# A change to a kernel

A Trainium2 kernel in Tile. Each change is traced through the code before it is run; then its result is given, and at the end why.

## The inputs

From the reference program:

~~~python
D_MODEL = 1024
BATCH = 1
SEQ = 512
DEPTH = 2
N_EVEN = (DEPTH + 1) // 2
N_ODD = DEPTH // 2
NSA_HEADS = 8
HEAD_DIM = 64
KV_GROUPS = 2
HEADS_PER_GROUP = NSA_HEADS // KV_GROUPS
N_BRANCH = 3
CMP_BLOCK = 32
CMP_STRIDE = 16
CMP_HIDDEN = 128
SEL_BLOCK = 64
SEL_TOPK = 8
WINDOW = 512
Q_BLOCK = 128
FORCE_BONUS = 1e4
NEG = -1e30
POOL_WIDTH = D_MODEL // 2
POOL_WINDOWS = (2, 4, 8, 16)
POOL_GROUPS = len(POOL_WINDOWS)
POOL_GROUP_DIM = POOL_WIDTH // POOL_GROUPS
NSA_WIDTH = NSA_HEADS * HEAD_DIM
KV_WIDTH = KV_GROUPS * HEAD_DIM
GATE_WIDTH = NSA_HEADS * N_BRANCH
IN_WIDTH = NSA_WIDTH + N_BRANCH * 2 * KV_WIDTH + GATE_WIDTH + POOL_WIDTH
MIX_WIDTH = NSA_WIDTH + POOL_WIDTH
CONV_WIDTH = 31
FFN_HIDDEN = -(-8 * D_MODEL // (3 * 256)) * 256
kernel_name = "hybrid_nsa_pool_conformer_swiglu"
_drawn_inputs = setup_inputs
def setup_inputs(seed: int = 0) -> dict:
    key = jax.random.key(seed)
    keys = iter(jax.random.split(key, 32))
    def nrm(shape, scale):
        return jax.random.normal(next(keys), shape, jnp.float32) * scale
    def gain(shape):
        return 1.0 + nrm(shape, 0.05)
    dh = HEAD_DIM
    return {
        "x": nrm((BATCH, SEQ, D_MODEL), 1.0),
        "mix_norm": gain((DEPTH, D_MODEL)),
        "ffn_norm": gain((DEPTH, D_MODEL)),
        "nsa_w_in": nrm((N_EVEN, D_MODEL, IN_WIDTH), D_MODEL ** -0.5),
        "cmp_pos_k": nrm((N_EVEN, CMP_BLOCK, dh), 0.1),
        "cmp_pos_v": nrm((N_EVEN, CMP_BLOCK, dh), 0.1),
        "cmp_k_w1": nrm((N_EVEN, CMP_BLOCK * dh, CMP_HIDDEN), (CMP_BLOCK * dh) ** -0.5),
        "cmp_k_w2": nrm((N_EVEN, CMP_HIDDEN, dh), CMP_HIDDEN ** -0.5),
        "cmp_v_w1": nrm((N_EVEN, CMP_BLOCK * dh, CMP_HIDDEN), (CMP_BLOCK * dh) ** -0.5),
        "cmp_v_w2": nrm((N_EVEN, CMP_HIDDEN, dh), CMP_HIDDEN ** -0.5),
        "pool_w": nrm((N_EVEN, POOL_GROUPS, POOL_GROUP_DIM, POOL_GROUP_DIM), POOL_GROUP_DIM ** -0.5),
        "pool_scale": gain((N_EVEN, POOL_WIDTH)),
        "mix_w_out": nrm((N_EVEN, MIX_WIDTH, D_MODEL), MIX_WIDTH ** -0.5),
        "conv_w_pw1": nrm((N_ODD, D_MODEL, 2 * D_MODEL), D_MODEL ** -0.5),
        "conv_b_pw1": nrm((N_ODD, 2 * D_MODEL), 0.02),
        "conv_w_dw": nrm((N_ODD, CONV_WIDTH, D_MODEL), CONV_WIDTH ** -0.5),
        "conv_b_dw": nrm((N_ODD, D_MODEL), 0.02),
        "conv_ln_g": gain((N_ODD, D_MODEL)),
        "conv_ln_b": nrm((N_ODD, D_MODEL), 0.02),
        "conv_w_pw2": nrm((N_ODD, D_MODEL, D_MODEL), D_MODEL ** -0.5),
        "conv_b_pw2": nrm((N_ODD, D_MODEL), 0.02),
        "ffn_w_gate": nrm((DEPTH, D_MODEL, FFN_HIDDEN), D_MODEL ** -0.5),
        "ffn_w_up": nrm((DEPTH, D_MODEL, FFN_HIDDEN), D_MODEL ** -0.5),
        "ffn_w_down": nrm((DEPTH, FFN_HIDDEN, D_MODEL), FFN_HIDDEN ** -0.5),
        "final_norm": gain((D_MODEL,)),
    }
def setup_inputs(seed=0):
    import zlib
    import numpy as np
    out = dict(_drawn_inputs(seed))
    spreads = {}
    factors = {'cmp_pos_k': 25.488,
     'conv_b_pw1': 5.523,
     'conv_b_dw': 3.191,
     'conv_ln_b': 6.6,
     'conv_b_pw2': 4.08}
    for name, (base, spread) in spreads.items():
        noise = np.random.default_rng([zlib.crc32(name.encode()), seed]).standard_normal(out[name].shape)
        drawn = base * np.exp(spread * noise) if base else spread * noise
        out[name] = __import__('jax').numpy.asarray(drawn.astype(out[name].dtype))
    for name, factor in factors.items():
        out[name] = (out[name] * factor).astype(out[name].dtype)
    return out
~~~

## The kernel

This version passes the check below. Parts that the changes do not touch are left out, as marked.

~~~python
from contextlib import ExitStack
import numpy as np
import concourse.bass as bass
from concourse import mybir
F32 = mybir.dt.float32
F32R = mybir.dt.float32r
AF = mybir.ActivationFunctionType
ALU = mybir.AluOpType
PSUM = bass.MemoryType.PSUM
P = 128
T = 512
D = 1024
KT = D // P
TB = T // P
NH = 8
DH = 64
NC = 31
FH = 2816
FT = FH // P
FCH = (8, 8, 6)
CW = 31
UW = D
POOLW = (2, 4, 8, 16)
ALL = slice(0, T)
HALF = (slice(0, T // 2), slice(T // 2, T))
C_ID = 0
C_ONE = 128
C_HALF = 256
C_ATT = 260
C_M = 0
C_MC = 512
C_SL = 640
C_VM = 896
C_CNT = 1024
C_Q = 1088
C_RM = 1092
C_SEL = 1093
NATT = 1349
V_MN = 0
V_FN = 16
V_FIN = 32
V_PS = 40
V_BP1 = 44
V_DW = 60
V_BDW = 308
V_LG = 316
V_LB = 324
V_BP2 = 332
V_PK = 340
V_PV = 356
NVEC = 372
EARLY = 2
LATE = ((6, 0, 8, "A"), (7, 0, 13, "A"), (2, 1, 10, "A"), (3, 1, 10, "A"))
PRB = 7
NDW = 24
LNPUMP = 2
VERB = True
LOG = []
BANKS = {"A": 2, "B": 3, "C": 2, "D": 1}
LAG = 2
def body(tc, I, out, dbg=None):
    nc = tc.nc
    dbg = dbg or {}
    pins = [False]
    wrote, used, rings = {}, {}, {}
    def tile_of(ap):
        return ap.tensor.name
    def ready(ap):
        return wrote.get(tile_of(ap), 0.0)
    class Engine:
        chain = 0.0
        def __init__(self, eng, cost):
            self.eng, self.cost, self.t, self.last = eng, cost, 0.0, None
        def __getattr__(self, name):
            def emit(*args, **kw):
                ins = getattr(self.eng, name)(*args, **kw)
                if pins[0]:
                    tc.keep_in_program_order(ins)
                aps = [a for a in (*args, *kw.values()) if isinstance(a, bass.AP)]
                out = kw.get("out", args[0] if args else None)
                start = max([self.t, used.get(tile_of(out), 0.0) + 0.06] + [ready(a) + 0.06 for a in aps])
                if self.last in [tile_of(a) for a in aps[1:]]:
                    start = max(start, self.t + self.chain)
                self.last = tile_of(out)
                self.t = start + self.cost(out, aps)
                wrote[tile_of(out)] = self.t
                if VERB: LOG.append((self.eng, tile_of(out), start, self.t))
                for a in aps:
                    used[tile_of(a)] = max(used.get(tile_of(a), 0.0), self.t)
                return ins
            return emit
    class Timed:
        def __init__(self, pool, key=None):
            self.pool, self.key = pool, key
        def tile(self, shape, dtype, name, tag=None, bufs=1):
            t = self.pool.tile(shape, dtype, name=name, tag=tag or name, bufs=bufs)
            ring = rings.setdefault((id(self), tag or name), [])
            ring.append(tile_of(t))
            if len(ring) > bufs:
                used[tile_of(t)] = used.get(ring[-1 - bufs], 0.0)
            return t
    def cols(ap):
        n = 1
        for d in ap.shape[1:]:
            n *= d
        return n
    V = Engine(nc.vector, lambda o, aps: 0.1 + cols(o) / 960)
    S = Engine(nc.scalar, lambda o, aps: (0.11 if len(aps) < 3 else 0.2) + cols(o) / 1220)
    G = Engine(nc.gpsimd, lambda o, aps: 0.15 + cols(o) / 476)
    V.chain = G.chain = 0.12
    E = Engine(nc.tensor, lambda o, aps: max(128, cols(o)) * (4 if aps[-1].dtype == F32 else 1) / 2400)
    units = []
    def unit(ap):
        units.append(ap)
        return len(units) - 1
    w_in, w_vg = I["w_in"], I["w_vg"]
# ... lines 117 to 129 left out
    def gu_units(l, c):
        return [(unit(I["w_gu"][l, 0, F0[c] + i]), unit(I["w_gu"][l, 1, F0[c] + i])) for i in range(FCH[c])]
    def dn_units(l, c):
        return [unit(I["w_dn"][l, j][:, F0[c] * P:(F0[c] + FCH[c]) * P]) for j in range(KT)]
    u_f0 = [(gu_units(0, c), dn_units(0, c)) for c in range(len(FCH))]
    u_p1 = [(unit(I["w_p1"][i]), unit(I["w_p1"][KT + i])) for i in range(KT)]
    u_p2, u_g = [], []
    for _ in range(2):
        u_p2.append([unit(I["w_p2"][j]) for j in range(KT)])
        u_g.append(gu_units(1, 0))
    u_f1 = [(gu_units(1, c) if c else u_g, dn_units(1, c)) for c in range(len(FCH))]
    u_last = dn_units(1, len(FCH) - 1)
    with tc.tile_pool(name="cn", bufs=1) as cn, tc.tile_pool(name="wp", bufs=1) as wp, \
            tc.tile_pool(name="xp", bufs=1) as xp, tc.tile_pool(name="ps", bufs=1, space=PSUM) as pp:
        cn, wp, xp, pp = (Timed(v) for v in (cn, wp, xp, pp))
        con = cn.tile([P, C_ATT], F32, name="con")
        vec = cn.tile([P, NVEC], F32, name="vec")
        x = [xp.tile([P, T], F32, name=f"x{j}") for j in range(KT)]
        ident = con[:, C_ID:C_ID + P]
        ones = con[:, C_ONE:C_ONE + P]
        raws, prepped = {}, {}
        st = {"load": 0, "prep": 0}
        def load_to(n):
            while st["load"] < min(n, len(units)):
                i = st["load"]
                cols = units[i].shape[1]
                r = wp.tile([P, UW], F32, name=f"raw{i}", tag="raw", bufs=3)
                nc.sync.dma_start(r[:, :cols], units[i])
                raws[i] = r
                st["load"] += 1
        def prep_to(n):
            while st["prep"] < min(n, len(units)):
                i = st["prep"]
                load_to(i + 1)
                cols = units[i].shape[1]
                h = wp.tile([P, UW], F32R, name=f"wh{i}", tag="wh", bufs=3)
                lo = wp.tile([P, UW], F32R, name=f"wl{i}", tag="wl", bufs=3)
                r = raws.pop(i)
                S.activation(h[:, :cols], r[:, :cols], AF.Copy)
                V.tensor_tensor(lo[:, :cols], r[:, :cols], h[:, :cols].bitcast(F32), op=ALU.subtract)
                prepped[i] = (h, lo)
                st["prep"] += 1
        def get(i, ahead=2):
            prep_to(i + ahead)
            load_to(i + ahead + 3)
            return prepped.pop(i)
# ... lines 176 to 182 left out
        aps = ExitStack()
        at = Timed(aps.enter_context(tc.tile_pool(name="at", bufs=1)))
        att = at.tile([P, NATT], F32, name="att")
        nc.sync.dma_start(att, I["con"][:, C_ATT:])
        load_to(3)
        def psum(tag, name, cols=T):
            return pp.tile([P, cols], F32, name=name, tag=tag, bufs=BANKS[tag])
        def mm3(ps, wh, wl, ah, al, first, last):
            E.matmul(ps, wh, ah, start=first, stop=False)
            E.matmul(ps, wh, al, start=False, stop=False)
            E.matmul(ps, wl, ah, start=False, stop=last)
        def linear(ps, w, hs, n=KT, off=0, first=True, last=True):
            wh, wl = w
            for k in range(n):
                c = slice((off + k) * P, (off + k + 1) * P)
                mm3(ps, wh[:, c], wl[:, c], hs[k][0], hs[k][1], first and k == 0, last and k == n - 1)
        def hilo(src, name, pool, tag, bufs, cols=T, g=None):
            h = pool.tile([P, cols], F32R, name=name + "h", tag=tag + "h", bufs=bufs)
            lo = pool.tile([P, cols], F32R, name=name + "l", tag=tag + "l", bufs=bufs)
            split(src, h, lo, g)
            return h, lo
        def split(src, h, lo, g=None):
            if g is None:
                S.activation(h, src, AF.Copy)
                V.tensor_tensor(lo, src, h.bitcast(F32), op=ALU.subtract)
            else:
                S.activation(h, src, AF.Copy, scale=g)
                V.scalar_tensor_tensor(lo, src, g, h.bitcast(F32), op0=ALU.mult, op1=ALU.subtract)
        def inv_sqrt(acc, eps, tag, bc, seg=ALL, sp=None, bank="D", fill=lambda t: None):
            n = seg.stop - seg.start
            nb = n // P
            if sp is None:
                sp = psum(bank, "st" + tag, 8)
                for b in range(nb):
                    E.matmul(sp[:, b:b + 1], acc[:, seg][:, b * P:(b + 1) * P], ones[:, 0:1], start=True, stop=True)
            v = xp.tile([P, TB], F32, name="v" + tag, tag="rv", bufs=2)
            V.tensor_scalar(v[:, :nb], sp[:, 0:nb], 1.0 / D, eps, op0=ALU.mult, op1=ALU.add)
            r = xp.tile([P, TB], F32, name="r" + tag, tag="rr", bufs=2)
            G.tensor_tensor(r[:, :nb], v[:, :nb], con[:, C_HALF:C_HALF + nb], op=ALU.pow)
            dg = xp.tile([P, T], F32, name="dg" + tag, tag="sq", bufs=2)
            for b in range(nb):
                V.tensor_scalar(dg[:, b * P:(b + 1) * P], ident, r[:, b:b + 1], None, op0=ALU.mult)
            fill(ready(dg))
            bp = psum(bank, "bp" + tag)
            E.matmul(bp[:, :n], ones, dg[:, :n], start=True, stop=True)
            S.activation(bc[:, seg], bp[:, :n], AF.Copy)
            return r
        def sumsq(tiles, tag, acc, seg=ALL):
            n = seg.stop - seg.start
            for j in range(KT):
                if j == 0:
                    S.activation(acc[:, seg], tiles[j][:, seg], AF.Square)
                else:
                    sq = xp.tile([P, T], F32, name=f"sq{tag}{j}", tag="sq", bufs=2)
                    S.activation(sq[:, :n], tiles[j][:, seg], AF.Square)
                    V.tensor_tensor(acc[:, seg], acc[:, seg], sq[:, :n], op=ALU.add)
                yield
        class Norm:
            def __init__(self, tag, gcol=None):
                self.tag, self.gcol = tag, gcol
                self.bc = xp.tile([P, T], F32, name="bc" + tag, tag="bc", bufs=1)
                self.acc = xp.tile([P, T], F32, name="acc" + tag, tag="acc", bufs=1)
                if gcol is not None:
                    self.hs = [tuple(xp.tile([P, T], F32R, name=f"xs{tag}{j}{p}", tag="xs" + p, bufs=KT) for p in "hl")
                               for j in range(KT)]
                self.sums = {}
            def add(self, j, seg=ALL):
                if self.gcol is not None:
                    split(x[j][:, seg], *(v[:, seg] for v in self.hs[j]), vec[:, self.gcol + j:self.gcol + j + 1])
                if j == 0:
                    self.sums[seg.start] = sumsq(x, f"{self.tag}{seg.start}", self.acc, seg)
                next(self.sums[seg.start])
            def done(self, seg=ALL, bank="D"):
                self.r = inv_sqrt(self.acc, 1e-6, f"{self.tag}{seg.start}", self.bc, seg, bank=bank)
        def norm_split(gcol, tag):
            nm = Norm(tag, gcol)
            for j in range(KT):
                nm.add(j)
            nm.done()
            return nm
        def gate_up(l, c, fp, us, nm, hid, seg=ALL, after=None, first=None):
            n = seg.stop - seg.start
            hs = [tuple(v[:, seg] for v in h) for h in nm.hs]
            for i in range(FCH[c]):
                t = f"{l}{c}{i}{seg.start}"
                if len(hid) <= i:
                    hid.append(tuple(fp.tile([P, T], F32R, name=f"hd{t}{p}", tag="hd" + p, bufs=8) for p in "hl"))
                g_ps = psum("A", "g" + t, n)
                linear(g_ps, get(us[i][0]), hs)
                if after:
                    after()
                u_ps = psum("B", "u" + t, n)
                linear(u_ps, get(us[i][1]), hs)
                if first and i == 0:
                    first()
                a = fp.tile([P, T], F32, name="a" + t, tag="a", bufs=3)[:, :n]
                bc = nm.bc[:, seg]
                V.tensor_tensor(a, g_ps, bc, op=ALU.mult)
                S.activation(a, a, AF.Silu)
                G.tensor_tensor(a, a, bc, op=ALU.mult)
                V.tensor_tensor(a, u_ps, a, op=ALU.mult)
                split(a, *(v[:, seg] for v in hid[i]))
                if after:
                    after()
        def down(l, c, us, hid, seg=ALL, after=None):
            hs = [tuple(v[:, seg] for v in h) for h in hid]
            for j in range(KT):
                d_ps = psum("C", f"d{l}{c}{j}{seg.start}", seg.stop - seg.start)
                linear(d_ps, get(us[j]), hs, n=FCH[c])
                V.tensor_tensor(x[j][:, seg], d_ps, x[j][:, seg], op=ALU.add)
                if after:
                    after(j)
        def run(gen):
            for _ in gen:
                pass
        def dump(name, ap):
            if name in dbg:
                nc.sync.dma_start(dbg[name], ap)
        nm = norm_split(V_MN, "m0")
        hs, rr, bc = nm.hs, nm.r, nm.bc
        with aps:
            cms = ExitStack()
            cm = Timed(cms.enter_context(tc.tile_pool(name="cm", bufs=1)))
            c2 = cm.tile([P, 8, 66, 2], F32, name="c2", tag="c2")
            for kv, u in enumerate((u_kc, u_vc)):
                ps = psum("A", f"c{kv}")
                linear(ps, get(u), hs)
                for g in range(2):
                    for par in range(2):
                        q0, o0 = g * DH, par * DH
                        src = ps[q0:q0 + DH, :].rearrange("p (m e two) -> p two e m", e=8, two=2)[:, par]
                        sc = bc[q0:q0 + DH, :].rearrange("p (m e two) -> p two e m", e=8, two=2)[:, par]
                        V.tensor_tensor(c2[o0:o0 + DH, :, 1 + 32 * g:33 + 32 * g, kv], src, sc, op=ALU.mult)
                pos = vec[:, V_PK + 16 * kv:V_PK + 16 * kv + 16].rearrange("p (h a) -> p a h", h=2)
                G.tensor_copy(c2[:, :, 0:66:65, kv], pos)
            def cmp_hidden():
                h = cm.tile([P, 8, 66, 2], F32R, name="c2h")
                lo = cm.tile([P, 8, 66, 2], F32R, name="c2l")
# ... lines 321 to 332 left out
                hn = cm.tile([P, T], F32, name="hn")
# ... lines 334 to 339 left out
                ge = cm.tile([P, 2, DH], F32, name="ge")
# ... lines 341 to 343 left out
            def steps(ps, u):
                w = get(u)
                for c in range(4):
                    linear(ps, w, hs[2 * c:2 * c + 2], n=2, off=2 * c, first=c == 0, last=c == 3)
                    yield
            def make_q(pr):
                ps = psum("A", f"q{pr}")
                yield from steps(ps, u_q[pr])
                q = xp.tile([P, T], F32, name=f"qf{pr}", tag="sq", bufs=2)
                V.scalar_tensor_tensor(q, ps, att[:, C_Q + pr:C_Q + pr + 1], bc, op0=ALU.mult, op1=ALU.mult)
                s = at.tile([P, 2, T], F32R, name=f"qs{pr}")
                S.activation(s[0:DH, 0], q[0:DH], AF.Copy)
                S.activation(s[DH:P, 1], q[DH:P], AF.Copy)
                V.tensor_tensor(s[DH:P, 0], q[0:DH], s[0:DH, 0].bitcast(F32), op=ALU.subtract)
                V.tensor_tensor(s[0:DH, 1], q[DH:P], s[DH:P, 1].bitcast(F32), op=ALU.subtract)
                qs[pr] = s
            def make_k(u, br):
                ps = psum("A", f"k{br}")
                linear(ps, get(u), hs)
                k = xp.tile([P, T], F32, name=f"kf{br}", tag="sq", bufs=2)
                V.tensor_tensor(k, ps, bc, op=ALU.mult)
                r = []
                for g in range(2):
                    h = at.tile([P, T], F32R, name=f"kh{br}{g}")
                    lo = at.tile([P, T], F32R, name=f"kl{br}{g}")
# ... lines 369 to 380 left out
            gkh = cm.tile([P, 64], F32R, name="gkh")
            gkl = cm.tile([P, 64], F32R, name="gkl")
# ... lines 383 to 387 left out
            kch = at.tile([P, 64], F32R, name="kch")
            kcl = at.tile([P, 64], F32R, name="kcl")
# ... lines 390 to 392 left out
            for g in range(2):
                rep = ge[:, 1, 32 * g:32 * g + 32].rearrange("p (o n) -> p o n", o=1).to_broadcast([P, 2, 32])
                gvh = cm.tile([P, 2, 32], F32R, name=f"gvh{g}", tag="gvh")
                gvl = cm.tile([P, 2, 32], F32R, name=f"gvl{g}", tag="gvl")
# ... lines 397 to 401 left out
                vm = cm.tile([P, P], F32, name=f"vm{g}", tag="vm")
                V.tensor_tensor(vm[0:DH], vps[0:DH], att[0:DH, C_VM:C_VM + P], op=ALU.mult)
                vch = at.tile([DH, P], F32R, name=f"vch{g}")
                vcl = at.tile([DH, P], F32R, name=f"vcl{g}")
# ... lines 406 to 408 left out
            vh = [at.tile([P, 5, P], F32R, name=f"vh{b}") for b in range(TB)]
            vl = [at.tile([P, 5, P], F32R, name=f"vl{b}") for b in range(TB)]
# ... lines 411 to 413 left out
            gate = at.tile([P, TB, 24], F32, name="gate")
# ... lines 415 to 433 left out
            def vf(v):
                return v.rearrange("p v d -> p (v d)")
            cms.close()
            ips = ExitStack()
            ap = Timed(ips.enter_context(tc.tile_pool(name="ap", bufs=1)))
            o_ps, ct = {}, {}
            def cmp_probs(pr):
# ... lines 441 to 449 left out
                t = ap.tile([P, TB, 2, 32], F32, name=f"ct{pr}", tag="ct", bufs=2)
# ... lines 451 to 454 left out
                m = ap.tile([P, TB, 2], F32, name=f"cm{pr}", tag="cm", bufs=2)
# ... lines 456 to 458 left out
                m2 = ap.tile([P, TB, 2], F32, name=f"cs{pr}", tag="cs", bufs=2)
                V.tensor_reduce(m2, t, axis=mybir.AxisListType.X, op=ALU.add)
                r = ap.tile([P, TB, 2], F32, name=f"cr{pr}", tag="cr", bufs=2)
# ... lines 462 to 466 left out
            def cmp_out(pr):
# ... lines 468 to 472 left out
                ch = ap.tile([P, T], F32R, name=f"ch{pr}", tag="pth", bufs=4)
                cl = ap.tile([P, T], F32R, name=f"cl{pr}", tag="ptl", bufs=4)
# ... lines 475 to 479 left out
            OFF = (0, 128, 384, 768)
            CHUNKS = ((0,), (1, 3), (2,))
            items = [(pr, s, br) for pr in range(4) for s in range(2) for br in (1, 2)]
            probs, parts = {}, {}
            def scores(n, b):
# ... lines 485 to 487 left out
                if n not in probs:
                    probs[n] = (ap.tile([P, 1280], F32, name=f"p{n}", tag="p", bufs=3),
                                ap.tile([P, TB], F32, name=f"mn{n}", tag="mn", bufs=3),
                                ap.tile([P, TB], F32, name=f"sm{n}", tag="sm", bufs=3),
                                ap.tile([P, TB], F32, name=f"rc{n}", tag="rc", bufs=3))
# ... lines 493 to 509 left out
            def turn(n, c):
# ... lines 511 to 518 left out
                h = ap.tile([P, T], F32R, name=f"pth{n}{c}", tag="pth", bufs=4)
                lo = ap.tile([P, T], F32R, name=f"ptl{n}{c}", tag="ptl", bufs=4)
# ... lines 521 to 523 left out
            def values(n, c):
                pr, s, br = items[n]
                v0 = ((br - 1) * 2 + pr // 2) * P + DH * (1 - s)
                h, lo = parts.pop((n, c))
                o = 0
                for kb in CHUNKS[c]:
                    nk = (TB - kb) * P
                    mm3(o_ps[pr][:, kb * P:T], vf(vh[kb])[:, v0:v0 + P], vf(vl[kb])[:, v0:v0 + P],
                        h[:, o:o + nk], lo[:, o:o + nk], False, s == 1 and br == 2 and c == 2)
                    o += nk
            def pair_out(pr):
                if pr == 0:
                    return hilo(o_ps[pr], f"mo{pr}", at, "mo", 1)
                return hilo(o_ps[pr], f"mo{pr}", xp, "xs", KT)
            def pool_branch(i):
# ... lines 539 to 541 left out
                u = ap.tile([P, 16 + T], F32, name=f"pu{i}", tag="s0", bufs=1)
# ... lines 543 to 545 left out
                while sh < w:
                    s = ap.tile([P, 16 + T], F32, name=f"pq{i}{sh}", tag="s1" if sh in (1, 4) else "s2", bufs=1)
# ... lines 548 to 551 left out
                d = ap.tile([P, T], F32, name=f"pd{i}")
                e = ap.tile([P, 16], F32, name=f"pe{i}", tag="pe", bufs=1)
# ... lines 554 to 558 left out
            def pool_out():
                wh, wl = get(u_pool)
                for i in range(4):
                    z_h, z_l = hilo(pd[i], f"pz{i}", xp, "xs", KT)
                    ps = psum("A", f"py{i}")
                    c = slice(i * P, (i + 1) * P)
                    mm3(ps, wh[:, c], wl[:, c], z_h, z_l, True, True)
                    mp.append(hilo(ps, f"mp{i}", xp, "xs", KT, g=vec[:, V_PS + i:V_PS + i + 1]))
                    yield
            def filler():
                for i in range(1, 4):
                    yield from make_q(i)
                    yield from pool_branch(i - 1)
                yield from pool_branch(3)
                yield from pool_out()
# ... lines 574 to 576 left out
            NI = len(items)
            for n in range(NI + LAG):
                m = n - LAG
                for k in range(4):
                    if n < NI:
                        scores(n, 3 - k)
                    if m >= 0:
# ... lines 584 to 587 left out
                        if k > 0:
                            values(m, k - 1)
                    next(fill, None)
                if n % 4 == 0 and 0 < n < NI:
                    cmp_probs(n // 4)
                if m >= 0 and m % 4 == 3:
                    mo.append(pair_out(m // 4))
            run(fill)
            ips.close()
            mixed = mp + mo
            for j in range(KT):
                ps = psum("A", f"op{j}")
                linear(ps, get(u_out[j]), mixed)
                V.tensor_tensor(x[j], ps, x[j], op=ALU.add)
                dump(f"x0_{j}", x[j])
        nm = norm_split(V_FN, "f0")
        dws = ExitStack()
        dwp = Timed(dws.enter_context(tc.tile_pool(name="dw", bufs=1)))
        dw = {}
        def tap(i, k):
            return vec[:, V_DW + i * CW + k:V_DW + i * CW + k + 1]
        def diag(i, k):
            if (i, k) not in dw:
                dw[i, k] = dwp.tile([P, P], F32, name=f"dw{i}_{k}", tag="dw", bufs=NDW)
                S.activation(dw[i, k], ident, AF.Copy, scale=tap(i, k))
            return dw[i, k]
        with tc.tile_pool(name="f0", bufs=1) as fp:
            fp = Timed(fp)
            for c in range(len(FCH)):
                hid = []
                gate_up(0, c, fp, u_f0[c][0], nm, hid)
                if c == len(FCH) - 1:
                    for i, k in [(i, k) for i, _, n, _ in LATE for k in range(n)][:NDW]:
                        diag(i, k)
                    nm = Norm("m1", V_MN + KT)
                    pins[0] = True
                    E.t = V.t = S.t = G.t = max(E.t, V.t, S.t, G.t)
                    down(0, c, u_f0[c][1], hid, after=nm.add)
                else:
                    down(0, c, u_f0[c][1], hid)
        for j in range(KT):
            dump(f"x1_{j}", x[j])
        hs, bc = nm.hs, nm.bc
        fps = ExitStack()
        fp = Timed(fps.enter_context(tc.tile_pool(name="f1", bufs=1)))
        cvs = ExitStack()
        cv = Timed(cvs.enter_context(tc.tile_pool(name="cv", bufs=1)))
        H = T // 2
        z = [cv.tile([P, CW - 1 + T], F32, name=f"z{i}") for i in range(KT)]
        za = [None if i < EARLY else cv.tile([P, T // 2], F32, name=f"za{i}") for i in range(KT)]
        bl = cv.tile([P, T], F32, name="bl")
        mu, ys = {}, {}
        def zc(i, hf):
            return za[i] if za[i] is not None and hf == 0 else z[i][:, CW - 1 + H * hf:CW - 1 + H * hf + H]
        jobs, means = [], []
        count, turns, subs = [0, 0], [0], [False]
        class Conv:
            def __init__(self, i, seg, rank):
                self.i, self.seg, self.rank = i, seg, rank
                self.n, self.t = seg.stop - seg.start, f"{i}_{seg.start}"
                self.left = list(range(CW))
                self.ps = self.acc = None
                self.turn, self.busy, self.tag = 0, False, "C"
                jobs.append(self)
                jobs.sort(key=lambda v: v.rank)
            def src(self, k):
                return z[self.i][:, self.seg.start + k:self.seg.start + k + self.n]
            def tensor(self, n, tag):
                self.busy, self.tag = True, tag
                self.ps = psum(tag, "cp" + self.t, self.n)
                ks = [self.left.pop(0) for _ in range(n)]
                for k in ks:
                    E.matmul(self.ps, diag(self.i, k), self.src(k), start=k == ks[0], stop=k == ks[-1])
                    self.busy = k != ks[-1]
                    yield
            def vector(self):
                k = self.left.pop(0)
                turns[0] += 1
                self.turn = turns[0]
                if self.ps is None:
                    self.ps = psum("C", "cp" + self.t, self.n)
                    V.tensor_scalar(self.ps, self.src(k), tap(self.i, k), None, op0=ALU.mult)
                else:
                    V.scalar_tensor_tensor(self.ps, self.src(k), tap(self.i, k), self.ps, op0=ALU.mult, op1=ALU.add)
            def pool(self):
                k = self.left.pop()
                if self.acc is None:
                    self.acc = cv.tile([P, T], F32, name="cl" + self.t, tag="cl", bufs=2)[:, :self.n]
                    S.activation(self.acc, self.src(k), AF.Identity, scale=tap(self.i, k), bias=vec[:, V_BDW + self.i:V_BDW + self.i + 1])
                    k = self.left.pop()
                pr = cv.tile([P, T], F32, name=f"pr{self.t}{k}", tag="pr", bufs=PRB)[:, :self.n]
                S.activation(pr, self.src(k), AF.Copy, scale=tap(self.i, k))
                G.tensor_tensor(self.acc, self.acc, pr, op=ALU.add)
            def finish(self):
                o = z[self.i][:, CW - 1:] if self.seg == ALL else zc(self.i, self.seg.start // H)
                if self.acc is None:
                    V.tensor_scalar(o, self.ps, vec[:, V_BDW + self.i:V_BDW + self.i + 1], None, op0=ALU.add)
                else:
                    V.tensor_tensor(o, self.ps, self.acc, op=ALU.add)
                jobs.remove(self)
                for hf in range(2):
                    if self.seg in (ALL, HALF[hf]):
                        means.append((self.i, hf))
        def vector_step():
            c = []
            for j in jobs:
# ... lines 694 to 699 left out
                elif j.ps is not None or sum(o.ps is not None and o.tag == "C" for o in jobs) < 2:
                    c.append(j)
            if not c:
                return False
            min((j for j in c[:2] if j.rank == c[0].rank), key=lambda v: v.turn).vector()
            return True
        def pool_step():
            for j in jobs:
                if ready(z[j.i]) > G.t + 0.2 or len(j.left) < 1 + (j.ps is None) + (j.acc is None):
                    continue
                if j.acc is None and sum(o.acc is not None for o in jobs) >= 2:
                    continue
                j.pool()
                return True
            return False
        def feed(until):
            while jobs and min(V.t, G.t) < until:
                e, step = (V, vector_step) if V.t <= G.t else (G, pool_step)
                if not step():
                    e.t += 0.1
        def flush(force=False):
            for i, hf in list(means):
                if (force or ready(zc(i, hf)) <= E.t) and (hf == 0 or subs[0]):
                    means.remove((i, hf))
                    if hf not in mu:
                        mu[hf] = psum("D", f"mu{hf}", H)
                    E.matmul(mu[hf], ones, zc(i, hf), start=count[hf] == 0, stop=count[hf] == KT - 1)
                    count[hf] += 1
        def bursts():
            for i, hf, n, tag in LATE:
                for j in jobs:
                    if (j.i, j.seg) == (i, HALF[hf]) and j.ps is None and len(j.left) > n:
                        yield from j.tensor(n, tag)
        def fill(until):
            while E.t < until:
                if next(burst, 1):
                    break
                flush()
                feed(E.t)
        def layer_norm(hf, fill=lambda t: None):
            seg = HALF[hf]
            sp = psum("B", f"sln{hf}", 8)
            for i in range(KT):
                zi = zc(i, hf)
                V.scalar_tensor_tensor(zi, mu[hf], -1.0 / D, zi, op0=ALU.mult, op1=ALU.add)
                sq = cv.tile([P, H], F32, name=f"lsq{hf}{i}", tag="lsq", bufs=3)
                S.activation(sq, zi, AF.Square)
                fill(ready(sq))
                for b in range(H // P):
                    E.matmul(sp[:, 4 * b:4 * b + 1], sq[:, b * P:(b + 1) * P], ones[:, 0:1],
                             start=i == 0 and b == 0, stop=i == KT - 1 and b == H // P - 1)
                yield
            subs[0] = True
            inv_sqrt(None, 1e-5, f"ln{hf}", bl, seg, sp[:, 0:8:4], "B", fill)
            for i in range(KT):
                zi = zc(i, hf)
                V.tensor_tensor(zi, zi, bl[:, seg], op=ALU.mult)
                S.activation(zi, zi, AF.Silu, scale=vec[:, V_LG + i:V_LG + i + 1], bias=vec[:, V_LB + i:V_LB + i + 1])
                h = cv.tile([P, H], F32R, name=f"ysh{hf}{i}", tag="ysh", bufs=KT)
                lo = cv.tile([P, H], F32R, name=f"ysl{hf}{i}", tag="ysl", bufs=KT)
                ys[hf, i] = (h, lo)
                S.activation(h, zi, AF.Copy)
                if i:
                    g, (h, lo) = zc(i - 1, hf), ys[hf, i - 1]
                    V.tensor_tensor(lo, g, h.bitcast(F32), op=ALU.subtract)
                yield
            h, lo = ys[hf, KT - 1]
            V.tensor_tensor(lo, zc(KT - 1, hf), h.bitcast(F32), op=ALU.subtract)
        for i in range(KT):
            a_ps = psum("A", f"pa{i}")
            linear(a_ps, get(u_p1[i][0], 3), hs)
            if i == 0:
                nm.done()
            flush()
            feed(E.t)
            ta = fp.tile([P, T], F32, name=f"ta{i}", tag="a", bufs=3)
            V.tensor_tensor(ta, a_ps, bc, op=ALU.mult)
            g_ps = psum("B", f"pg{i}")
            linear(g_ps, get(u_p1[i][1], 3), hs)
            flush()
            feed(E.t)
            tg = fp.tile([P, T], F32, name=f"tg{i}", tag="a", bufs=3)
            V.tensor_tensor(tg, g_ps, bc, op=ALU.mult)
            S.activation(tg, tg, AF.Sigmoid, bias=vec[:, V_BP1 + KT + i:V_BP1 + KT + i + 1])
            G.memset(z[i][:, 0:CW - 1], 0.0)
            feed(S.t)
            V.scalar_tensor_tensor(z[i][:, CW - 1:], ta, vec[:, V_BP1 + i:V_BP1 + i + 1], tg, op0=ALU.add, op1=ALU.mult)
            if i < EARLY:
                Conv(i, ALL, 0)
            else:
                Conv(i, HALF[0], 0)
                Conv(i, HALF[1], 1)
        if VERB: print('PW1', E.t, V.t, G.t, S.t)
        silu = cv.tile([P, 1], F32, name="silu")
        S.activation(silu, ident[:, 0:1], AF.Silu)
        burst = bursts()
        while any(j.rank == 0 for j in jobs):
            t = E.t
            fill(E.t + 0.01)
            if E.t == t:
                E.t += 0.2
                feed(E.t)
        flush(True)
        run(layer_norm(0, fill))
        fill(ready(ys[0, KT - 1][1]) - 2.0)
        if VERB: print("LNA", E.t, V.t, G.t, [(j.i, j.seg, len(j.left)) for j in jobs])
        nm = Norm("f1", V_FN + KT)
        hid = []
        bg = layer_norm(1)
        def background():
            if E.t < V.t - 3:
                return
            if jobs:
                feed(E.t)
            flush()
            if not jobs:
                flush(True)
                for _ in range(LNPUMP):
                    next(bg, None)
        for hf, seg in enumerate(HALF):
            if hf == 1:
                if VERB: print("PW2B", E.t, V.t, G.t, [(j.i, j.seg, len(j.left)) for j in jobs], count)
                while jobs:
                    E.t += 0.2
                    feed(E.t)
                flush(True)
                run(bg)
            for j in range(KT):
                ps = psum("B", f"p2{hf}{j}", H)
                linear(ps, get(u_p2[hf][j], 3), [ys[hf, i] for i in range(KT)])
                feed(E.t)
                V.scalar_tensor_tensor(x[j][:, seg], ps, vec[:, V_BP2 + j:V_BP2 + j + 1], x[j][:, seg], op0=ALU.add, op1=ALU.add)
                dump(f"x2_{j}", x[j]) if hf == 1 else None
                nm.add(j, seg)
            gate_up(1, 0, fp, u_f1[0][0][hf], nm, hid, seg, background, lambda: nm.done(seg, "A"))
            if VERB: print("GU", hf, E.t, V.t, G.t)
        pins[0] = False
        E.t = V.t = 0
        cvs.close()
        down(1, 0, u_f1[0][1], hid)
        for c in range(1, len(FCH)):
            hid = []
            gate_up(1, c, fp, u_f1[c][0], nm, hid)
            if c < len(FCH) - 1:
                down(1, c, u_f1[c][1], hid)
        fin = Norm("fin")
        for hf, us in enumerate((u_f1[-1][1], u_last)):
            seg = HALF[hf]
            down(1, len(FCH) - 1, us, hid, seg, lambda j: fin.add(j, seg))
            fin.done(seg)
            for j in range(KT):
                o = fp.tile([P, T // 2], F32, name=f"o{hf}{j}", tag="a", bufs=3)
                V.scalar_tensor_tensor(o, x[j][:, seg], vec[:, V_FIN + j:V_FIN + j + 1], fin.bc[:, seg],
                                               op0=ALU.mult, op1=ALU.mult)
                nc.sync.dma_start(out[j][:, seg], o)
        fps.close()
# ... lines 856 to 889 left out
def _tiles(w):
    k, n = w.shape
    return np.ascontiguousarray(w.reshape(k // P, P, n // P, P).transpose(2, 1, 0, 3)).reshape(n // P, P, k)
def _cols(v):
    return np.asarray(v).reshape(-1, P).T
# ... lines 895 to 903 left out
    vec = np.concatenate([_cols(mix_norm), _cols(ffn_norm), _cols(final_norm), _cols(a(pool_scale)[0]),
                          _cols(a(conv_b_pw1)[0]), dw, _cols(a(conv_b_dw)[0]), _cols(a(conv_ln_g)[0]),
                          _cols(a(conv_ln_b)[0]), _cols(a(conv_b_pw2)[0]), pos[0], pos[1]], axis=1)
# ... lines 907 to 919 left out
def kernel(**inputs):
# ... lines 921 to 925 left out
    I = {k: nc.dram_tensor("in_" + k, v.shape, F32, kind="ExternalInput").ap() for k, v in arrs.items()}
    out = nc.dram_tensor("out_0_dram", (KT, P, T), F32, kind="ExternalOutput").ap()
# ... lines 928 to 933 left out
~~~

## The check

Each version is built for the chip and then run in the instruction-level simulator with its race detector on. The run must end, and the outputs must be finite and agree with the reference within bounds. A version can fail by a data race, a semaphore race, a deadlock, NaN or inf, wrong values, a read of memory that it has not written, or a refusal by the build. The simulator fills memory that was never written with NaN and refuses most reads of bytes that still belong to an earlier tile. Tile gives a tile its slot at its first write; tiles of one tag take their slots in the order in which the code first writes them, while other ready work may be reordered; a deadlock over slots is found when the kernel is built. The race detector takes semaphore waits and drains, with what follows from them, as order. Queue order serves between TensorE's matmuls and transposes, except in the row-tile case below; on another engine it does not order a compute instruction's write after an earlier compute instruction's read, whatever the distance. It also counts as data races, when nothing orders them, two engines on one PSUM bank and 32-partition quadrant, reads included; two matmuls from different row tiles of one tiling mode into one bank and quadrant; and two Pool instructions in which different Q7 cores both read or both write the same 16 partitions, the cores being counted from each operand's start partition. A wait on an engine's compute instruction covers its earlier compute instructions. Most reads of SBUF or PSUM bytes last written under another tensor's name are refused, padding included.

## Change 1, to the kernel above

~~~diff
--- before.py
+++ after.py
@@ -50,10 +50,11 @@
 V_PV = 356
 NVEC = 372
 EARLY = 2
-LATE = ((6, 0, 8, "A"), (7, 0, 13, "A"), (2, 1, 10, "A"), (3, 1, 10, "A"))
+LATE = ((6, 0, 8, "A"), (7, 0, 13, "A"), (2, 1, 10, "C"), (3, 1, 10, "C"))
 PRB = 7
 NDW = 24
 LNPUMP = 2
+GAHEAD = 1.3
 VERB = True
 LOG = []
 BANKS = {"A": 2, "B": 3, "C": 2, "D": 1}
@@ -66,7 +67,7 @@
     def tile_of(ap):
         return ap.tensor.name
     def ready(ap):
-        return wrote.get(tile_of(ap), 0.0)
+        return wrote.get(tile_of(ap), (0.0,))[0]
     class Engine:
         chain = 0.0
         def __init__(self, eng, cost):
@@ -78,15 +79,17 @@
                     tc.keep_in_program_order(ins)
                 aps = [a for a in (*args, *kw.values()) if isinstance(a, bass.AP)]
                 out = kw.get("out", args[0] if args else None)
-                start = max([self.t, used.get(tile_of(out), 0.0) + 0.06] + [ready(a) + 0.06 for a in aps])
+                waits = [used.get(tile_of(out))] + [wrote.get(tile_of(a)) for a in aps]
+                start = max([self.t] + [w[0] + 0.06 for w in waits if w and w[1] is not self])
                 if self.last in [tile_of(a) for a in aps[1:]]:
                     start = max(start, self.t + self.chain)
                 self.last = tile_of(out)
                 self.t = start + self.cost(out, aps)
-                wrote[tile_of(out)] = self.t
+                wrote[tile_of(out)] = (self.t, self)
                 if VERB: LOG.append((self.eng, tile_of(out), start, self.t))
                 for a in aps:
-                    used[tile_of(a)] = max(used.get(tile_of(a), 0.0), self.t)
+                    if (used.get(tile_of(a)) or (0.0,))[0] < self.t:
+                        used[tile_of(a)] = (self.t, self)
                 return ins
             return emit
     class Timed:
@@ -97,7 +100,7 @@
             ring = rings.setdefault((id(self), tag or name), [])
             ring.append(tile_of(t))
             if len(ring) > bufs:
-                used[tile_of(t)] = used.get(ring[-1 - bufs], 0.0)
+                used[tile_of(t)] = used.get(ring[-1 - bufs])
             return t
     def cols(ap):
         n = 1
@@ -208,7 +211,7 @@
             else:
                 S.activation(h, src, AF.Copy, scale=g)
                 V.scalar_tensor_tensor(lo, src, g, h.bitcast(F32), op0=ALU.mult, op1=ALU.subtract)
-        def inv_sqrt(acc, eps, tag, bc, seg=ALL, sp=None, bank="D", fill=lambda t: None):
+        def inv_sqrt(acc, eps, tag, bc, seg=ALL, sp=None, bank="D", keep=None):
             n = seg.stop - seg.start
             nb = n // P
             if sp is None:
@@ -218,25 +221,17 @@
             v = xp.tile([P, TB], F32, name="v" + tag, tag="rv", bufs=2)
             V.tensor_scalar(v[:, :nb], sp[:, 0:nb], 1.0 / D, eps, op0=ALU.mult, op1=ALU.add)
             r = xp.tile([P, TB], F32, name="r" + tag, tag="rr", bufs=2)
+            if keep is not None:
+                keep.append(r)
             G.tensor_tensor(r[:, :nb], v[:, :nb], con[:, C_HALF:C_HALF + nb], op=ALU.pow)
+            yield
             dg = xp.tile([P, T], F32, name="dg" + tag, tag="sq", bufs=2)
             for b in range(nb):
                 V.tensor_scalar(dg[:, b * P:(b + 1) * P], ident, r[:, b:b + 1], None, op0=ALU.mult)
-            fill(ready(dg))
+            yield
             bp = psum(bank, "bp" + tag)
             E.matmul(bp[:, :n], ones, dg[:, :n], start=True, stop=True)
             S.activation(bc[:, seg], bp[:, :n], AF.Copy)
-            return r
-        def sumsq(tiles, tag, acc, seg=ALL):
-            n = seg.stop - seg.start
-            for j in range(KT):
-                if j == 0:
-                    S.activation(acc[:, seg], tiles[j][:, seg], AF.Square)
-                else:
-                    sq = xp.tile([P, T], F32, name=f"sq{tag}{j}", tag="sq", bufs=2)
-                    S.activation(sq[:, :n], tiles[j][:, seg], AF.Square)
-                    V.tensor_tensor(acc[:, seg], acc[:, seg], sq[:, :n], op=ALU.add)
-                yield
         class Norm:
             def __init__(self, tag, gcol=None):
                 self.tag, self.gcol = tag, gcol
@@ -245,45 +240,64 @@
                 if gcol is not None:
                     self.hs = [tuple(xp.tile([P, T], F32R, name=f"xs{tag}{j}{p}", tag="xs" + p, bufs=KT) for p in "hl")
                                for j in range(KT)]
-                self.sums = {}
+                self.sq, self.r = {}, []
             def add(self, j, seg=ALL):
+                self.scalar(j, seg)
+                self.vector(j, seg)
+            def scalar(self, j, seg=ALL):
                 if self.gcol is not None:
-                    split(x[j][:, seg], *(v[:, seg] for v in self.hs[j]), vec[:, self.gcol + j:self.gcol + j + 1])
+                    S.activation(self.hs[j][0][:, seg], x[j][:, seg], AF.Copy, scale=vec[:, self.gcol + j:self.gcol + j + 1])
                 if j == 0:
-                    self.sums[seg.start] = sumsq(x, f"{self.tag}{seg.start}", self.acc, seg)
-                next(self.sums[seg.start])
-            def done(self, seg=ALL, bank="D"):
-                self.r = inv_sqrt(self.acc, 1e-6, f"{self.tag}{seg.start}", self.bc, seg, bank=bank)
-        def norm_split(gcol, tag):
-            nm = Norm(tag, gcol)
-            for j in range(KT):
-                nm.add(j)
-            nm.done()
-            return nm
-        def gate_up(l, c, fp, us, nm, hid, seg=ALL, after=None, first=None):
+                    S.activation(self.acc[:, seg], x[j][:, seg], AF.Square)
+                else:
+                    self.sq[j] = xp.tile([P, T], F32, name=f"sq{self.tag}{seg.start}{j}", tag="sq", bufs=2)
+                    S.activation(self.sq[j][:, seg], x[j][:, seg], AF.Square)
+            def vector(self, j, seg=ALL):
+                if self.gcol is not None:
+                    h, lo = (v[:, seg] for v in self.hs[j])
+                    V.scalar_tensor_tensor(lo, x[j][:, seg], vec[:, self.gcol + j:self.gcol + j + 1], h.bitcast(F32),
+                                           op0=ALU.mult, op1=ALU.subtract)
+                if j:
+                    V.tensor_tensor(self.acc[:, seg], self.acc[:, seg], self.sq[j][:, seg], op=ALU.add)
+            def stages(self, seg=ALL, bank="D"):
+                return inv_sqrt(self.acc, 1e-6, f"{self.tag}{seg.start}", self.bc, seg, bank=bank, keep=self.r)
+        def gate_up(l, c, fp, us, nm, hid, seg=ALL, after=None, norm=None, ahead=2):
             n = seg.stop - seg.start
             hs = [tuple(v[:, seg] for v in h) for h in nm.hs]
+            bc = nm.bc[:, seg]
+            after = after or (lambda: None)
+            late = []
             for i in range(FCH[c]):
                 t = f"{l}{c}{i}{seg.start}"
                 if len(hid) <= i:
                     hid.append(tuple(fp.tile([P, T], F32R, name=f"hd{t}{p}", tag="hd" + p, bufs=8) for p in "hl"))
+                h, lo = (v[:, seg] for v in hid[i])
+                a = fp.tile([P, T], F32, name="a" + t, tag="a", bufs=3)[:, :n]
                 g_ps = psum("A", "g" + t, n)
-                linear(g_ps, get(us[i][0]), hs)
-                if after:
-                    after()
+                linear(g_ps, get(us[i][0], ahead), hs)
+                after()
+                if late:
+                    late.pop()()
+                def gate():
+                    V.tensor_tensor(a, g_ps, bc, op=ALU.mult)
+                    S.activation(a, a, AF.Silu)
+                    G.tensor_tensor(a, a, bc, op=ALU.mult)
+                if norm and i == 0:
+                    next(norm)
+                    next(norm)
+                else:
+                    gate()
                 u_ps = psum("B", "u" + t, n)
-                linear(u_ps, get(us[i][1]), hs)
-                if first and i == 0:
-                    first()
-                a = fp.tile([P, T], F32, name="a" + t, tag="a", bufs=3)[:, :n]
-                bc = nm.bc[:, seg]
-                V.tensor_tensor(a, g_ps, bc, op=ALU.mult)
-                S.activation(a, a, AF.Silu)
-                G.tensor_tensor(a, a, bc, op=ALU.mult)
+                linear(u_ps, get(us[i][1], ahead), hs)
+                if norm and i == 0:
+                    next(norm, None)
+                    gate()
+                after()
                 V.tensor_tensor(a, u_ps, a, op=ALU.mult)
-                split(a, *(v[:, seg] for v in hid[i]))
-                if after:
-                    after()
+                S.activation(h, a, AF.Copy)
+                late.append(lambda a=a, h=h, lo=lo: V.tensor_tensor(lo, a, h.bitcast(F32), op=ALU.subtract))
+                if i == FCH[c] - 1:
+                    late.pop()()
         def down(l, c, us, hid, seg=ALL, after=None):
             hs = [tuple(v[:, seg] for v in h) for h in hid]
             for j in range(KT):
@@ -298,8 +312,11 @@
         def dump(name, ap):
             if name in dbg:
                 nc.sync.dma_start(dbg[name], ap)
-        nm = norm_split(V_MN, "m0")
-        hs, rr, bc = nm.hs, nm.r, nm.bc
+        nm = Norm("m0", V_MN)
+        for j in range(KT):
+            nm.add(j)
+        run(nm.stages())
+        hs, rr, bc = nm.hs, nm.r[0], nm.bc
         with aps:
             cms = ExitStack()
             cm = Timed(cms.enter_context(tc.tile_pool(name="cm", bufs=1)))
@@ -600,7 +617,9 @@
                 linear(ps, get(u_out[j]), mixed)
                 V.tensor_tensor(x[j], ps, x[j], op=ALU.add)
                 dump(f"x0_{j}", x[j])
-        nm = norm_split(V_FN, "f0")
+        nm = Norm("f0", V_FN)
+        for j in range(KT):
+            nm.add(j)
         dws = ExitStack()
         dwp = Timed(dws.enter_context(tc.tile_pool(name="dw", bufs=1)))
         dw = {}
@@ -615,7 +634,7 @@
             fp = Timed(fp)
             for c in range(len(FCH)):
                 hid = []
-                gate_up(0, c, fp, u_f0[c][0], nm, hid)
+                gate_up(0, c, fp, u_f0[c][0], nm, hid, norm=nm.stages() if c == 0 else None)
                 if c == len(FCH) - 1:
                     for i, k in [(i, k) for i, _, n, _ in LATE for k in range(n)][:NDW]:
                         diag(i, k)
@@ -713,8 +732,8 @@
                 return True
             return False
         def feed(until):
-            while jobs and min(V.t, G.t) < until:
-                e, step = (V, vector_step) if V.t <= G.t else (G, pool_step)
+            while jobs and (V.t < until or G.t < until + GAHEAD):
+                e, step = (V, vector_step) if V.t <= G.t - GAHEAD else (G, pool_step)
                 if not step():
                     e.t += 0.1
         def flush(force=False):
@@ -736,21 +755,35 @@
                     break
                 flush()
                 feed(E.t)
-        def layer_norm(hf, fill=lambda t: None):
+        def layer_norm(hf, fill=None):
+            late = []
+            def sums():
+                i, sq = late.pop(0)
+                for b in range(H // P):
+                    E.matmul(sp[:, 4 * b:4 * b + 1], sq[:, b * P:(b + 1) * P], ones[:, 0:1],
+                             start=i == 0 and b == 0, stop=i == KT - 1 and b == H // P - 1)
             seg = HALF[hf]
             sp = psum("B", f"sln{hf}", 8)
             for i in range(KT):
                 zi = zc(i, hf)
                 V.scalar_tensor_tensor(zi, mu[hf], -1.0 / D, zi, op0=ALU.mult, op1=ALU.add)
-                sq = cv.tile([P, H], F32, name=f"lsq{hf}{i}", tag="lsq", bufs=3)
+                sq = cv.tile([P, H], F32, name=f"lsq{hf}{i}", tag="lsq", bufs=4)
                 S.activation(sq, zi, AF.Square)
-                fill(ready(sq))
-                for b in range(H // P):
-                    E.matmul(sp[:, 4 * b:4 * b + 1], sq[:, b * P:(b + 1) * P], ones[:, 0:1],
-                             start=i == 0 and b == 0, stop=i == KT - 1 and b == H // P - 1)
+                late.append((i, sq))
+                if fill:
+                    fill(ready(sq))
+                    sums()
+                elif i > 1:
+                    sums()
+                if i % 2:
+                    yield
+            subs[0] = True
+            while late:
+                sums()
+            for _ in inv_sqrt(None, 1e-5, f"ln{hf}", bl, seg, sp[:, 0:8:4], "B"):
+                if fill:
+                    fill(V.t + 0.8)
                 yield
-            subs[0] = True
-            inv_sqrt(None, 1e-5, f"ln{hf}", bl, seg, sp[:, 0:8:4], "B", fill)
             for i in range(KT):
                 zi = zc(i, hf)
                 V.tensor_tensor(zi, zi, bl[:, seg], op=ALU.mult)
@@ -768,14 +801,20 @@
         for i in range(KT):
             a_ps = psum("A", f"pa{i}")
             linear(a_ps, get(u_p1[i][0], 3), hs)
-            if i == 0:
-                nm.done()
             flush()
             feed(E.t)
             ta = fp.tile([P, T], F32, name=f"ta{i}", tag="a", bufs=3)
-            V.tensor_tensor(ta, a_ps, bc, op=ALU.mult)
+            if i == 0:
+                norm = nm.stages()
+                next(norm)
+                next(norm)
+            else:
+                V.tensor_tensor(ta, a_ps, bc, op=ALU.mult)
             g_ps = psum("B", f"pg{i}")
             linear(g_ps, get(u_p1[i][1], 3), hs)
+            if i == 0:
+                next(norm, None)
+                V.tensor_tensor(ta, a_ps, bc, op=ALU.mult)
             flush()
             feed(E.t)
             tg = fp.tile([P, T], F32, name=f"tg{i}", tag="a", bufs=3)
@@ -807,8 +846,6 @@
         hid = []
         bg = layer_norm(1)
         def background():
-            if E.t < V.t - 3:
-                return
             if jobs:
                 feed(E.t)
             flush()
@@ -830,8 +867,11 @@
                 feed(E.t)
                 V.scalar_tensor_tensor(x[j][:, seg], ps, vec[:, V_BP2 + j:V_BP2 + j + 1], x[j][:, seg], op0=ALU.add, op1=ALU.add)
                 dump(f"x2_{j}", x[j]) if hf == 1 else None
-                nm.add(j, seg)
-            gate_up(1, 0, fp, u_f1[0][0][hf], nm, hid, seg, background, lambda: nm.done(seg, "A"))
+                nm.scalar(j, seg)
+                if j:
+                    nm.vector(j - 1, seg)
+            nm.vector(KT - 1, seg)
+            gate_up(1, 0, fp, u_f1[0][0][hf], nm, hid, seg, background, nm.stages(seg, "A"), 3)
             if VERB: print("GU", hf, E.t, V.t, G.t)
         pins[0] = False
         E.t = V.t = 0
@@ -846,7 +886,7 @@
         for hf, us in enumerate((u_f1[-1][1], u_last)):
             seg = HALF[hf]
             down(1, len(FCH) - 1, us, hid, seg, lambda j: fin.add(j, seg))
-            fin.done(seg)
+            run(fin.stages(seg))
             for j in range(KT):
                 o = fp.tile([P, T // 2], F32, name=f"o{hf}{j}", tag="a", bufs=3)
                 V.scalar_tensor_tensor(o, x[j][:, seg], vec[:, V_FIN + j:V_FIN + j + 1], fin.bc[:, seg],
~~~

### Trace

1. Hunks, in order.
- `LATE`: the last two entries move from PSUM tag "A" to "C". `GAHEAD = 1.3` is new.
- `ready`, `emit`, `Timed.tile`: the Python time model now stores (time, engine) pairs.
- `inv_sqrt`: becomes a generator with two yields. Tags rv, rr, sq and bank D, A or B.
- `sumsq` is removed. `Norm` gains `scalar`, `vector`, `stages`; squares go to `sq[:, seg]`, tag sq (2 slots).
- `gate_up`: `a` is made earlier, the gate precedes the up product, the low-half subtract is delayed, and `norm` and `ahead` are new.
- m0, f0, m1, f1, fin: callers of the generator change.
- `feed`: Pool is kept ahead of Vector by `GAHEAD`.
- `layer_norm`: delayed `sums`, lsq from 3 to 4 slots, more yields.
- `background`: the early return goes.

2. Time model. Is any pair compared with a float? `ready` takes `[0]`, with default `(0.0,)`. `waits` may hold None, filtered by `if w and w[1] is not self`. A ring entry may copy None into `used`, and `(used.get(...) or (0.0,))[0]` handles that. The time model picks the emission order and, through `feed`, which engine takes a tap; dropping same-engine terms removes no semaphore, since Tile derives waits from accesses.

3. Generators. Is every one exhausted? m0 and fin use `run`. f0: `next`, `next`, then `next(norm, None)` at i=0. The first stops after the pow, the second after dg, the third runs the ones matmul and writes bc. m1 does the same at PW1 i=0, f1 in each half. layer_norm loops over all of it. `rr = nm.r[0]` comes after `run`, so the list holds r.

4. Is bc written before it is read? At i=0 `gate()` stands after `next(norm, None)`, whose `S.activation(bc[:, seg], ...)` precedes it; for i=1 to 7 gate runs at once. In PW1, ta0 is multiplied after the same point and tg after that. The closure `gate` runs inside its own iteration, so `a` and `g_ps` are the right ones.

5. Delayed subtract. i=0 appends one lambda with a, h, lo bound; at i=1 it runs after the g product; at i=7 (or i=5 in the 6-wide chunk) lambda i-1 is popped first and the last at the end. All hid lows exist before `down`. Tag "a" has 3 slots: at i, a(i) and a(i-1) are live, so no shortage.

6. Norm squares. In f1: scalar 0 (acc), scalar 1 (sq1), vector 0, scalar 2 (sq2), vector 1, scalar 3 (sq3). sq3 takes sq1's slot, whose reader `vector(1)` is already emitted. The last is `vector(KT - 1, seg)`, before `gate_up`. Writes and reads both use `[:, seg]`, so in the second half columns 256 to 511 only: nothing unwritten is read. `inv_sqrt` writes and reads dg[:, :256].

7. Could dg tiles overflow tag sq? In the first half of f1, background may stop between layer norm 1's dg and its matmul, while the norm makes its own dg. That is 2 tiles for 2 slots; rv and rr likewise hold 2.

8. Bank A in `gate_up`, first half: g0 live, then st (freed by the Vector read), then bp in the freed slot. g0 is released only by gate, which needs bc. Slots come from a free pool, so bp takes st's slot. g1 follows bp's S copy. Nothing else holds A: (6,0) and (7,0) are rank 0 and finish in the `while any(j.rank == 0...)` loop, and the other two have left A.

9. Bank D at PW1 i=0: st, then bp, one slot, with the Vector read of st between. `flush` finds `means` empty, as the first `Conv` is made at the end of that trip. mu[0] comes later.

10. Weights with `ahead=3`: `get(i, 3)` prepares i+2, which needs the wh slot of i-1, whose matmuls are already emitted. raw i+3 to i+5 fill three slots after raw i+2 is popped. No cycle.

11. layer_norm sums. With `fill`: one `sums()` per trip. Without: at i=2 it pops 0, at i=7 pops 5, and `while late` pops 6 and 7. Three squares live, four slots. start only at i=0 b=0: the Trainium skill's PSUM page says the start matmul clears bits over the bank and a clear bit makes the next write overwrite, so column 4 starts properly. The last sums precede the Vector read of sp.

12. `subs[0] = True` now precedes the remaining sums; mu[1] in D needs mu[0] free, and all eight subtractions are already emitted.

13. Space, lsq one slot more. In bytes per partition, 32-byte padding. Constants: 1056+1504=2560. Weights 9×4096=36864. xp: 16384+4096+2048+2048+64+64+32768=57472. dw 24×512=12288. f1: 32768+6144=38912. cv: z 8×2176=17408, za 6144, bl 2048, cl 4096, pr 14336, lsq 4096, ys 16384, silu 32, in all 64544. Sum: 212640. The SBUF page gives about 208 KiB usable, about 212,800. It fits with about 200 bytes to spare on the printed tiles.

14. `feed` termination: if V.t ≥ until, then G.t < until+1.3 makes V.t > G.t−1.3, so Pool is chosen; otherwise Vector or Pool advances. Every trip advances a clock. Pool's extra lead is bounded by `>= 2` accumulators and by `len(j.left) < 1 + ...`, which leaves Vector a tap.

15. Tag C is the sharp place. `tensor` takes C without the `< 2` test. Suppose two rank 0 vector jobs hold both slots when (2,1) starts: its matmul waits for a finish on Vector. Can Vector reach an operation on (2,1) before that finish? `min(... j.rank == c[0].rank ...)` prefers rank 0 while one is eligible; eligibility partly lies in left-out lines of `vector_step`. Rank 0 jobs on C need only Vector, Scalar and Pool, no later matmul. Rank 0 is finished before layer_norm(0) is emitted.

16. After rank 0: (2,1) and (3,1) are first in rank 1. If Vector opens one, `j.ps is None` makes `bursts` skip it; if TensorE opened one, it counts in `o.tag == "C"`. So in that phase C holds at most two. `down` uses C after all jobs end.

17. `background` without its return: it only emits more, each matmul before its Vector reader; ysh slots reused belong to ys[0,i], whose p2 matmuls precede.

18. Forecast: no certain fault is found. The riskiest new access is the C write in `tensor`, where a deadlock would need rank 0 jobs to be passed over while holding both slots; the rank choice in `vector_step` argues against it. The SBUF margin is thin but positive. A pass is expected.

Verdict before the run: it passes the check (chance of passing: 77 in 100).

### Result

The version passed the check.

## Why change 1 passed

A near version deadlocked:

~~~text
DeadlockException: Deadlock detected!
Tile g1000_6559 (needed by I-6560, InstMatmult from kernel.py::76) is waiting for a slot of tag 'A' of pool 'ps' (bufs=2); all of that tag's slots are held by cp2_256_5951, cp3_256_6010.
Tile raw127_6648 (needed by I-6649, InstDMACopy from kernel.py::159) is waiting for a slot of tag 'raw' of pool 'wp' (bufs=3); all of that tag's slots are held by raw124_6485, raw125_6525, raw126_6595.
If the tiles on a line above must be live at the same time, raise bufs= for their tag or give some of them another tag.
  line 930, in kernel: with _tile.TileContext(nc) as tc:
~~~

From that version to this one (the hunks that bear on the fault; 11 others are left out):

~~~diff
--- before.py
+++ after.py
@@ -51,8 +51,9 @@
 NVEC = 372
 EARLY = 2
-LATE = ((6, 0, 8, "A"), (7, 0, 13, "A"), (2, 1, 10, "A"), (3, 1, 10, "A"))
+LATE = ((6, 0, 8, "A"), (7, 0, 13, "A"), (2, 1, 10, "C"), (3, 1, 10, "C"))
 PRB = 7
 NDW = 24
 LNPUMP = 2
+GAHEAD = 1.3
 VERB = True
 LOG = []
@@ -716,6 +733,6 @@
             return False
         def feed(until):
-            while jobs and min(V.t, G.t) < until:
-                e, step = (V, vector_step) if V.t <= G.t else (G, pool_step)
+            while jobs and (V.t < until or G.t < until + GAHEAD):
+                e, step = (V, vector_step) if V.t <= G.t - GAHEAD else (G, pool_step)
                 if not step():
                     e.t += 0.1
@@ -810,6 +847,4 @@
         bg = layer_norm(1)
         def background():
-            if E.t < V.t - 3:
-                return
             if jobs:
                 feed(E.t)
~~~

The place most exposed is PSUM tag "A" while second-half convolutions are still open. The near version kept `(2, 1, 10, "A"), (3, 1, 10, "A")`. Its message shows `cp2_256` and `cp3_256` holding both "A" slots while the first gate product, `g1000`, waits. Their release needs `finish()` on Vector, which `feed` in `background()` can emit only after that product's `linear`.

With `pins[0] = True`, Vector work emitted earlier likely stands in front: the multiply that reads `g_ps`, or a `prep_to` subtraction that wants a `wl` slot that the stuck product must free. The stalled `raw127` fits this; the message does not name the Vector instruction.

Change 1 gives both jobs tag "C". From PW1 until `jobs` is empty, only `Conv` draws on "C": `gate_up` takes "A" and "B", `layer_norm` takes "B", and the f1 norm takes "A". `down` uses "C" after `while jobs` has ended. So `g1000` no longer depends on those jobs.

The starting kernel had the same "A" entries and passed; likely its clocks put the two finishes before `g1000`. `GAHEAD` and the dropped early return shift emission times too, so the runs do not isolate the tag. The rule is in the message: a tile waits while all slots of its tag are held.

On a chip. No chip run of this version is shown, and a pass in the simulator leaves that open.

The trace in hindsight. Step 8 decided it with "the other two have left A"; steps 15 and 16 followed the jobs to "C", resting on left-out lines of `vector_step`.

Step 7 is false: background "may stop between layer norm 1's dg and its matmul, while the norm makes its own dg". One `after()` call precedes the norm's stages, and `LNPUMP = 2` takes `bg` only past i=3. Its dg comes on the sixth yield, at the third pumping call or later, after the norm's matmul. The two dg tiles therefore never meet there.

Step 1 is wrong that `layer_norm` has "more yields": it goes from 16 (8 and 8) to 14 (4, 2 and 8). Step 14's "leaves Vector a tap" holds only while `j.ps is None`; once it is set, Pool may take the last tap.

Step 13 recounts to 212640 bytes, about 200 spare. The pass settles the doubts about left-out tiles' space and a "C" deadlock for this build.

To carry over. When accumulators stay open across emitted phases under pinned program order, check that they do not hold all slots of their PSUM tag when a later phase draws on it before the instruction that releases them is emitted.
